# A change to a kernel

A Trainium2 kernel in Tile. Each change is traced through the code before it is run; then its result is given, and at the end why.

## The inputs

From the reference program:

~~~python
D_MODEL = 1024
BATCH = 1
SEQ = 1024
DEPTH = 2
DEC_BATCH = 1
DEC_SEQ = 64
PAST_LEN = 256
CHUNK = 64
N_MIXERS = 2
N_ATTN = (DEPTH + 1) // 2
N_HGRN = DEPTH // 2
N_HEADS = 16
N_KV = 4
HEAD_DIM = 64
GROUP = N_HEADS // N_KV
ROT_DIM = HEAD_DIM // 4
ROPE_THETA = 500000.0
WINDOW = 128
WIN_CHUNKS = WINDOW // CHUNK
Q_DIM = N_HEADS * HEAD_DIM
KV_DIM = N_KV * HEAD_DIM
HG_EXPAND = 128
HG_HEADS = D_MODEL // HG_EXPAND
HG_DK = HG_EXPAND
HG_DV = D_MODEL // HG_HEADS
HG_F = HG_HEADS * HG_DK
D_FF = 4 * D_MODEL
EPS = 1e-5
kernel_name = "hybrid_swa_sink_hgrn2_stream_step"
_drawn_inputs = setup_inputs
def setup_inputs(seed: int = 0) -> dict:
    key = jax.random.key(seed)
    ks = jax.random.split(key, 20)
    f32 = jnp.float32
    def nrm(k, shape, scale):
        return jax.random.normal(k, shape, f32) * scale
    cache_rows = min(WINDOW, PAST_LEN)
    return {
        "x_prompt": nrm(ks[0], (BATCH, SEQ, D_MODEL), 1.0),
        "x_sample": nrm(ks[1], (DEC_BATCH, DEC_SEQ, D_MODEL), 1.0),
        "cache_k": nrm(ks[2], (N_ATTN, DEC_BATCH, cache_rows, N_KV, HEAD_DIM), 1.0),
        "cache_v": nrm(ks[3], (N_ATTN, DEC_BATCH, cache_rows, N_KV, HEAD_DIM), 1.0),
        "state_s": nrm(ks[4], (N_HGRN, DEC_BATCH, HG_HEADS, HG_DK, HG_DV), 0.5),
        "mixer_norm": 1.0 + nrm(ks[5], (DEPTH, D_MODEL), 0.01),
        "mlp_norm": 1.0 + nrm(ks[6], (DEPTH, D_MODEL), 0.01),
        "attn_w_qkv": nrm(ks[7], (N_ATTN, D_MODEL, Q_DIM + 2 * KV_DIM), D_MODEL ** -0.5),
        "attn_w_o": nrm(ks[8], (N_ATTN, Q_DIM, D_MODEL), Q_DIM ** -0.5),
        "attn_sinks": nrm(ks[9], (N_ATTN, N_HEADS), 0.5),
        "hgrn_w_in": nrm(ks[10], (N_HGRN, D_MODEL, 2 * HG_F + 2 * D_MODEL), D_MODEL ** -0.5),
        "hgrn_lb": nrm(ks[11], (N_HGRN, HG_F), 1.0),
        "hgrn_out_norm": 1.0 + nrm(ks[12], (N_HGRN, HG_DV), 0.01),
        "hgrn_w_o": nrm(ks[13], (N_HGRN, D_MODEL, D_MODEL), D_MODEL ** -0.5),
        "mlp_w_up": nrm(ks[14], (DEPTH, D_MODEL, D_FF), D_MODEL ** -0.5),
        "mlp_w_down": nrm(ks[15], (DEPTH, D_FF, D_MODEL), D_FF ** -0.5),
        "final_norm": 1.0 + nrm(ks[16], (D_MODEL,), 0.01),
    }
def setup_inputs(seed=0):
    import zlib
    import numpy as np
    out = dict(_drawn_inputs(seed))
    spreads = {}
    factors = {'state_s': 7.595,
     'mixer_norm': 5.296,
     'mlp_norm': 4.599,
     'attn_sinks': 8.0,
     'hgrn_out_norm': 8.0,
     'final_norm': 5.687}
    for name, (base, spread) in spreads.items():
        noise = np.random.default_rng([zlib.crc32(name.encode()), seed]).standard_normal(out[name].shape)
        drawn = base * np.exp(spread * noise) if base else spread * noise
        out[name] = __import__('jax').numpy.asarray(drawn.astype(out[name].dtype))
    for name, factor in factors.items():
        out[name] = (out[name] * factor).astype(out[name].dtype)
    return out
~~~

## The kernel

This version passes the check below. Parts that the changes do not touch are left out, as marked.

~~~python
import math
from contextlib import ExitStack
import concourse.bass as bass
import concourse.tile as tile
from concourse import mybir
from concourse.masks import make_identity
F32 = mybir.dt.float32
F32R = mybir.dt.float32r
U8 = mybir.dt.uint8
BF16 = mybir.dt.bfloat16
AF = mybir.ActivationFunctionType
ALU = mybir.AluOpType
AX = mybir.AxisListType
PSUM = bass.MemoryType.PSUM
P = 128
D = 1024
KT = D // P
TP = 1024
TS = 64
T = TP + TS
CH64 = ((0, 384), (384, 384), (768, 320))
CH3 = ((0, 364), (364, 362), (726, 362))
CHF = ((0, 416), (416, 416), (832, 256))
NH = 16
NKV = 4
HD = 64
NF = 32
EPS = 1e-5
NLEV = 5
NA = 6
class Trunk:
    def __init__(self, ctx, tc, A, O):
        self.ctx, self.tc, self.nc, self.A, self.O = ctx, tc, tc.nc, A, O
        nc = self.nc
        self.cp = ctx.enter_context(tc.tile_pool(name="const", bufs=1))
        self.wp = ctx.enter_context(tc.tile_pool(name="weights", bufs=2))
        cp = self.cp
        nc.scalar.preload_act_table_set("natural_log_exp_and_others")
        self.mm = ctx.enter_context(tc.tile_pool(name="mm", bufs=3, space=PSUM))
        self.more, self.turn = None, 0
        self.queue = nc.sync
        self.xp = [None] * 4
        self.xh = [cp.tile([P, T], F32R, name=f"xh{k}") for k in range(KT)]
        self.xl = [cp.tile([P, T], F32R, name=f"xl{k}") for k in range(KT)]
        self.ident = cp.tile([P, P], F32, name="ident")
        self.ones = cp.tile([P, P], F32, name="ones")
        self.eps = cp.tile([P, 1], F32, name="eps")
        self.gains = cp.tile([P, 5, KT], F32, name="gains")
        nc.sync.dma_start(self.gains[:], A["gains"])
    def new_norm(self):
        self.due = {0, 1, 2}
        self.ss = self.rstd = self.cp.tile([P, T], F32, name="ss", tag="ss")
    def pair(self, p, dt=F32):
        return self.cp.tile([P, 2, T], dt, name=f"pair{p}", tag=f"pair{p}")
    def x(self, k):
        return self.xp[k // 2][:, k % 2, :]
    def consts(self):
        nc = self.nc
        make_identity(nc, self.ident[:])
        nc.vector.memset(self.ones[:], 1.0)
        nc.vector.memset(self.eps[:], EPS)
    def weight(self, src, n=8, into=None):
        nc = self.nc
        hi, lo = into or (self.wp.tile([P, 8, P], F32R, name=f"w{t}", tag=f"w{t}") for t in ("hi", "lo"))
        for a in range(0, n, 4):
            b = min(4, n - a)
            raw = self.wp.tile([P, 4, P], F32, name="raw", tag="raw", bufs=3)
            self.queue.dma_start(raw[:, :b, :], src[:, a:a + b, :])
            nc.scalar.copy(hi[:, a:a + b, :], raw[:, :b, :])
            nc.vector.tensor_sub(lo[:, a:a + b, :], raw[:, :b, :], hi[:, a:a + b, :].bitcast(F32))
        return [(hi[:, k, :], lo[:, k, :]) for k in range(n)]
    def product(self, w, ins, c, ps=None):
        nc = self.nc
        s, n = self.CH[c]
        ps = ps or self.bank()
        last = len(ins) - 1
        for i, ((wh, wl), (ih, il)) in enumerate(zip(w, ins)):
            nc.tensor.matmul(ps[:, :n], wh, ih[:, s:s + n], start=i == 0, stop=False)
            nc.tensor.matmul(ps[:, :n], wh, il[:, s:s + n], start=False, stop=False)
            nc.tensor.matmul(ps[:, :n], wl, ih[:, s:s + n], start=False, stop=i == last)
        return ps[:, :n], s, n
    def scaled(self, c):
        if c in self.due:
            self.due.remove(c)
            self.norm_scale(c)
    def bank(self):
        self.turn = (self.turn + 1) % 8
        pool = self.more if self.more and self.turn < 5 else self.mm
        return pool.tile([P, 512], F32, name="mm", tag="mm")
    def xin(self):
        return [(self.xh[k], self.xl[k]) for k in range(KT)]
    def scale_part(self, gi, k, c):
        nc = self.nc
        s, n = self.CH[c]
        x = self.x(k)[:, s:s + n]
        g = self.gains[:, gi, k:k + 1]
        nc.scalar.activation(self.xh[k][:, s:s + n], x, AF.Copy, scale=g)
        nc.vector.scalar_tensor_tensor(self.xl[k][:, s:s + n], x, g, self.xh[k][:, s:s + n].bitcast(F32),
                                       ALU.mult, ALU.subtract)
    def square_part(self, k, c, sq=None):
        nc = self.nc
        s, n = self.CH[c]
        x = self.x(k)[:, s:s + n]
        if k == 0:
            nc.scalar.activation(self.ss[:, s:s + n], x, AF.Square)
        else:
            sq = sq or self.small(n, k % 2)
            nc.scalar.activation(sq[:, :n], x, AF.Square)
            return nc.vector.tensor_add(self.ss[:, s:s + n], self.ss[:, s:s + n], sq[:, :n])
    def small(self, n, i):
        if n <= 8:
            return self.wp.tile([P, 8], F32, name="s", tag=f"s{i}", bufs=1)
        if n <= 384:
            return self.wp.tile([P, 384], F32, name="n", tag=f"n{i}", bufs=1)
        return self.big.tile([P, 512], F32, name="m", tag=f"m{i}", bufs=1)
    def inv_root(self, out, ps, n, dim):
        nc = self.nc
        v, y = self.small(n, 0), self.small(n, 1)
        nc.scalar.activation(out, ps, AF.Ln, bias=self.eps[:, 0:1], scale=1.0 / dim)
        nc.vector.tensor_scalar(v[:, :n], ps, 1.0 / dim, EPS, ALU.mult, ALU.add)
        nc.scalar.activation(out, out, AF.Exp, scale=-0.5)
        nc.scalar.activation(y[:, :n], out, AF.Square)
        nc.vector.tensor_mul(y[:, :n], y[:, :n], v[:, :n])
        nc.vector.tensor_scalar(y[:, :n], y[:, :n], -0.5, 1.5, ALU.mult, ALU.add)
        nc.vector.tensor_mul(out, out, y[:, :n])
    def norm_scale(self, c):
        nc = self.nc
        s, n = self.CH[c]
        ps = self.bank()
        nc.tensor.matmul(ps[:, :n], self.ones[:], self.ss[:, s:s + n], start=True, stop=True)
        self.inv_root(self.rstd[:, s:s + n], ps[:, :n], n, D)
    def split(self, k, c):
        nc = self.nc
        s, n = self.CH[c]
        nc.scalar.copy(self.xh[k][:, s:s + n], self.x(k)[:, s:s + n])
        nc.vector.tensor_sub(self.xl[k][:, s:s + n], self.x(k)[:, s:s + n], self.xh[k][:, s:s + n].bitcast(F32))
    def attention(self):
        nc, tc, A, O = self.nc, self.tc, self.A, self.O
        with ExitStack() as ctx:
            ap = ctx.enter_context(tc.tile_pool(name="attn", bufs=1))
            self.CH = CH64
            psA = ctx.enter_context(tc.tile_pool(name="psA", bufs=1, space=PSUM))
            self.xp = [self.pair(p) for p in range(4)]
            self.queue = nc.gpsimd
            wv = [self.weight(A["w_qkv"][0])]
            for c, (s, n) in enumerate(self.CH):
                for h in range(4):
                    nc.sync.dma_start(self.xp[h][:, :, s:s + n], A["x"][:, 2 * h:2 * h + 2, s:s + n])
                if c == 0:
                    wv.append(self.weight(A["w_qkv"][1]))
            self.consts()
            self.new_norm()
            vt = ap.tile([P, 2, T], F32, name="vt", tag="qs", bufs=2)
            ps = []
            for c in range(3):
                for k in range(KT):
                    self.scale_part(0, k, c)
                for t in range(2):
                    b = psA.tile([P, 512], F32, name="v", tag=("sc", "pt")[c - 1], bufs=2) if c else None
                    ps.append(self.product(wv[t], self.xin(), c, b)[0])
            for c in range(3):
                for k in range(KT):
                    self.square_part(k, c, k and ap.tile([P, 384], F32, name="sq", tag=f"t{k % 2}", bufs=3))
            for c, (s, n) in enumerate(self.CH):
                self.scaled(c)
                for t in range(2):
                    nc.vector.tensor_mul(vt[:, t, s:s + n], ps[2 * c + t], self.rstd[:, s:s + n])
            sink = ap.tile([P, 8], F32, name="sink")
            nsink = ap.tile([P, 8], F32, name="nsink")
            nc.sync.dma_start(sink[:], A["sinks"])
            nc.vector.tensor_scalar(nsink[:], sink[:], -1.0, None, ALU.mult)
            tab = self.pair(3)
            cr, sr = tab[:, 0, :], tab[:, 1, :]
            nc.sync.dma_start(tab[:], A["rope"])
            for c, (s, n) in enumerate(self.CH):
                nc.vector.tensor_mul(cr[:, s:s + n], cr[:, s:s + n], self.rstd[:, s:s + n])
                nc.vector.tensor_mul(sr[:, s:s + n], sr[:, s:s + n], self.rstd[:, s:s + n])
            vtok = ap.tile([P, 10, 256], F32, name="vtok")
            nc.vector.memset(vtok[0:64, 9, :], 0.0)
            nc.sync.dma_start(vtok[:, 8, :], A["cache_v"])
            ptts = self.cp.tile([P, T], F32, name="ptts", tag="ss")
            ptts = [ptts[:, 384 * u:384 * u + 384].rearrange("p (n t) -> p n t", t=P) for u in range(2)]
            pbuf = [ap.tile([P, 2, 384], F32, name=f"p{i}") for i in range(2)]
            vone = [ap.tile([P, 2, 64], F32, name=f"vone{i}") for i in range(3)]
            for t in pbuf + vone:
                nc.gpsimd.memset(t[:], 0.0)
            def values(t):
                nc.sync.dma_start(O["v"][t], vt[:, t, TP - 128:T])
                for b in range(0, 9, 4):
                    pt = psA.tile([P, 4, P], F32, name="pt", tag="pt", bufs=2)
                    if b < 8:
                        for i in range(4):
                            nc.tensor.transpose(pt[:, i, :], vt[:, t, (b + i) * P:(b + i + 1) * P], self.ident[:])
                        nc.scalar.copy(vtok[:, b:b + 4, t * P:(t + 1) * P], pt[:])
                    else:
                        nc.tensor.transpose(pt[:, 0, :], vt[:, t, T - P:T], self.ident[:])
                        nc.scalar.copy(vtok[64:, 9, t * P:(t + 1) * P], pt[64:, 0, :])
            kd = [ap.tile([P, 1216], F32, name=f"kd{g}") for g in range(NKV)]
            for g in range(NKV):
                nc.sync.dma_start(kd[g][:, T:], A["cache_k"][g])
            def rope(pa, pb, place):
                wa, wb = self.weight(A["w_qkv"][pa]), self.weight(A["w_qkv"][pb])
                for c in range(3):
                    ps, s, n = self.product(wa, self.xin(), c)
                    t0 = ap.tile([P, 384], F32, name="t0", tag="t0", bufs=3)[:, :n]
                    t1 = ap.tile([P, 384], F32, name="t1", tag="t1", bufs=3)[:, :n]
# ... lines 207 to 210 left out
                    for half, (u, tab_, op) in enumerate(((t0, sr, ALU.subtract), (t1, cr, ALU.add))):
                        t2 = ap.tile([P, 384], F32, name="t2", tag="t2", bufs=2)[:, :n]
# ... lines 213 to 216 left out
            def place_k(half, u, s, n):
                for j in range(NKV):
                    src = u[32 * j:32 * j + 32, :]
                    for r in (32 * half, 64 + 32 * half):
                        (nc.gpsimd if r < 64 else nc.sync).dma_start(kd[j][r:r + 32, s:s + n], src)
                if s + n == T:
                    nc.sync.dma_start(O["k"][half], u[:, TP - 128 - s:n])
            for i, _ in enumerate(rope(2, 3, place_k)):
                if i < 2:
                    values(i)
            def q_group(g, qs):
                qs.append(ap.tile([P, 17, 2, 64], F32, name="qs", tag="qs", bufs=2))
                def place_q(half, u, s, n):
                    for j in range(4):
                        src = u[32 * j:32 * j + 32, :].rearrange("p (c t) -> p c t", t=64)
                        r = 64 * (j // 2) + 32 * half
                        dst = qs[0][r:r + 32, s // 64:(s + n) // 64, j % 2, :]
                        (nc.gpsimd if g == 0 and r >= 64 else nc.sync).dma_start(dst, src)
                yield from rope(4 + 2 * g, 5 + 2 * g, place_q)
            def heads(g, qs):
                o = self.xp[g] = self.pair(g)
                def scores(m):
                    cs = (2 * m, 2 * m + 1) if m < 8 else (16,)
                    ni = len(cs)
                    if m < 8:
                        vo, dv = vone[m % 3], slice(g * 64, g * 64 + 64)
                        nc.gpsimd.tensor_copy(vo[:64, 0, :], vtok[:64, m, dv])
                        if m:
                            nc.gpsimd.tensor_copy(vo[64:, 1, :], vtok[64:, m - 1, dv])
                    nmax = ap.tile([P, 2, 2], F32, name="nmax", tag="nmax", bufs=3)
                    den = ap.tile([P, 2, 2], F32, name="den", tag="den", bufs=3)
                    es = ap.tile([P, 2, 2], F32, name="es", tag="es", bufs=3)
                    ps = [psA.tile([P, 2, 256], F32, name="sc", tag="sc", bufs=2) for u in range(2)]
                    sp = []
                    for i, c in enumerate(cs):
                        w0 = max(0, c - 2)
                        k0, kn = (TP, 192) if c == 16 else (w0 * 64, (c + 1 - w0) * 64)
                        off = 192 if c == 16 else 192 * (i + 1) - kn
                        for u in range(2):
                            r = slice(64 * u, 64 * u + 64)
                            st = qs[0][r, c, :, :].rearrange("p h t -> p (h t)")
                            nc.tensor.matmul(ps[u][:, i, :kn], st, kd[g][r, k0:k0 + kn], start=True, stop=True)
                        sp.append((kn, off))
                    for u in range(2):
                        if m == 0:
                            for i, (kn, _) in enumerate(sp):
                                nc.vector.reduce_max(nmax[:, u, i:i + 1], ps[u][:, i, :kn], axis=AX.X)
                        else:
                            nc.vector.reduce_max(nmax[:, u, :ni], ps[u][:, :ni, :192], axis=AX.X)
                    ns = nsink[:, 2 * g:2 * g + 2].unsqueeze(2).to_broadcast([P, 2, ni])
                    sk = sink[:, 2 * g:2 * g + 2].unsqueeze(2).to_broadcast([P, 2, ni])
                    nc.vector.scalar_tensor_tensor(nmax[:, :, :ni], nmax[:, :, :ni], -0.125, ns, ALU.mult, ALU.min)
                    nc.vector.tensor_add(es[:, :, :ni], nmax[:, :, :ni], sk)
                    pb = pbuf[m % 2]
                    for u in range(2):
                        for i, (kn, off) in enumerate(sp):
                            nc.scalar.activation(pb[:, u, off:off + kn], ps[u][:, i, :kn], AF.Exp,
                                                 bias=nmax[:, u, i:i + 1], scale=0.125,
                                                 accum_out=den[:, u, i:i + 1])
                    nc.scalar.activation(es[:, :, :ni], es[:, :, :ni], AF.Exp)
                    nc.vector.tensor_add(den[:, :, :ni], den[:, :, :ni], es[:, :, :ni])
                    nc.vector.reciprocal(den[:, :, :ni], den[:, :, :ni])
                    return m, cs, ni, 2 * ni, den, pb
                def values_(m, cs, ni, nu, den, pb):
                    kts = range(0 if 0 < m < 8 else 1, 3)
                    for u in range(2):
                        pt = psA.tile([P, 4, P], F32, name="pt", tag="pt", bufs=2)
                        for kt in kts:
                            nc.tensor.transpose(pt[:, kt, :], pb[:, u, kt * P:(kt + 1) * P], self.ident[:])
                        nc.scalar.copy(ptts[u][:, kts[0]:, :], pt[:, kts[0]:3, :])
                    po = psA.tile([P, 2, 2, 128], F32, name="po", tag="po")
                    dv = slice(g * 64, g * 64 + 64)
                    for u in range(2):
                        def term(kt, out, v, start, stop):
                            nc.tensor.matmul(out, ptts[u][:, kt, :], v, start=start, stop=stop)
                        if m == 0:
                            term(1, po[:, 0, u, :64], vone[0][:, 0, :], True, True)
                            term(2, po[:, 1, u, :64], vtok[:, 0, dv], True, True)
                        elif m < 8:
                            term(1, po[:, :, u, :64], vone[m % 3][:], True, False)
                            term(0, po[:, 0, u, :64], vtok[:, m - 1, dv], False, False)
                            term(2, po[:, 1, u, :64], vtok[:, m, dv], False, True)
                        else:
                            term(1, po[:, 0, u, :64], vtok[:, 9, dv], True, False)
                            term(2, po[:, 0, u, :64], vtok[:, 8, dv], False, True)
                    ob = ap.tile([P, 4, 64], F32, name="ob", tag="ob")
                    nc.vector.tensor_tensor(ob[:, :nu, :].rearrange("p (i u) d -> p i u d", u=2), po[:, :ni, :, :64],
                                            den[:, :, :ni].rearrange("p u i -> p i u").unsqueeze(3)
                                            .to_broadcast([P, ni, 2, 64]), ALU.mult)
                    pq = psA.tile([P, 4, 128], F32, name="pq", tag="po")
                    for i in range(ni):
                        nc.tensor.transpose(pq[:, i, :], ob[:, 2 * i:2 * i + 2, :].rearrange("p u d -> p (u d)"),
                                            self.ident[:])
                    for e in range(2):
                        t0 = cs[0] * 64
                        dst = o[:, e, t0:t0 + 64 * ni].rearrange("p (c t) -> p c t", t=64)
                        nc.scalar.copy(dst, pq[:, :ni, e * 64:e * 64 + 64])
                nxt = scores(0)
                for m in range(9):
                    cur, nxt = nxt, scores(m + 1) if m < 8 else None
                    yield
                    values_(*cur)
                    yield
            def drain(g):
                for _ in g:
                    pass
            def mixed(main, fill, num):
                acc = 0.0
                for _ in main:
                    acc += num
                    while acc >= 1.0:
                        acc -= 1.0
                        next(fill, None)
                drain(fill)
            qs = [[] for _ in range(NKV)]
            drain(q_group(0, qs[0]))
            for g in range(3):
# ... lines 334 to 336 left out
            mixed(heads(3, qs[3]), out, 12 / 18)
            self.queue = nc.sync
    def mix_out(self, wa, wb, res, gi):
        nc = self.nc
        def take(p):
            for k in (2 * p, 2 * p + 1):
                for c in range(3):
                    self.split(k, c)
            self.xp[p] = self.pair(p)
            nc.sync.dma_start(self.xp[p][:], res[:, 2 * p:2 * p + 2, :])
        def acc(w, ins, d, c):
            ps, s, n = self.product(w, ins, c)
            nc.vector.tensor_add(self.x(d)[:, s:s + n], self.x(d)[:, s:s + n], ps)
# ... lines 350 to 377 left out
                    self.square_part(k - 1, c)
    def recurrence(self):
        nc, tc, A, O = self.nc, self.tc, self.A, self.O
        with ExitStack() as ctx:
            hp = ctx.enter_context(tc.tile_pool(name="hgrn", bufs=1))
            self.CH = CH64
            pb = ctx.enter_context(tc.tile_pool(name="psB", bufs=4, space=PSUM))
            def bank(shape):
                return pb.tile(shape, F32, name="pb", tag="pb")
            lb = hp.tile([P, 8], F32, name="lb")
            om = hp.tile([P, 8], F32, name="om")
            on = hp.tile([P, 1], F32, name="on")
            masks = hp.tile([P, 512], U8, name="masks")
            reset = hp.tile([P, T], BF16, name="reset")
            mf = hp.tile([P, 512], F32, name="mf", tag="tmp", bufs=2)
            nc.sync.dma_start(mf[:], A["masks"])
            nc.vector.tensor_copy(masks[:], mf[:])
            mlev = [masks[:, 64 * i:64 * i + 64] for i in range(NLEV + 1)]
            mdiag = masks[:, 384:]
            nc.sync.dma_start(on[:], A["out_norm"])
            nc.sync.dma_start(lb[:], A["lb"])
            nc.vector.memset(reset[:], 1.0)
            nc.vector.memset(reset[:].rearrange("p (c t) -> p c t", t=64)[:, :, 0:1], 0.0)
            nc.vector.tensor_sub(om[:], lb[:], lb[:])
            nc.scalar.activation(om[:], om[:], AF.Exp)
            nc.vector.reciprocal(lb[:], om[:])
            nc.vector.tensor_mul(lb[:], lb[:], om[:])
            nc.vector.tensor_sub(lb[:], lb[:], lb[:])
            nc.vector.tensor_scalar(om[:], lb[:], -1.0, 1.0, ALU.mult, ALU.add)
            sct = [hp.tile([P, 9, P], F32, name=f"sct{i}") for i in range(1)]
            for t in sct:
                nc.gpsimd.memset(t[:], 0.0)
            for p in range(4):
                nc.sync.dma_start(self.xd[:, 2 * p:2 * p + 2, :], self.xp[p][:])
                self.xp[p] = None
            def sig(out, z, sign):
                nc.scalar.activation(out, z, AF.Exp, scale=-sign)
                nc.scalar.activation(out, out, AF.Ln, bias=1.0)
                nc.scalar.activation(out, out, AF.Exp, scale=-1.0)
            def proj(piece):
                w = self.weight(A["w_in"][piece])
                z = hp.tile([P, T], F32, name="z", tag="z", bufs=3)
                for c in range(3):
                    ps, s, n = self.product(w, self.xin(), c)
                    self.scaled(c)
                    nc.vector.tensor_mul(z[:, s:s + n], ps, self.rstd[:, s:s + n])
                return z
            def tmp():
                return hp.tile([P, T], F32, name="tmp", tag="tmp", bufs=2)
            def gates(h):
                r = {}
                z = proj(8 + h)
                r["f"] = f = hp.tile([P, T], F32, name="f", tag="f")
                bk = self.pair(3) if h % 2 else hp.tile([P, 2, T], F32, name="bk", tag="bk")
                r["b"], r["kk"] = b, kk = bk[:, 0, :], bk[:, 1, :]
                o_, l_ = om[:, h:h + 1], lb[:, h:h + 1]
                sig(f[:], z[:], 1.0)
                nc.vector.tensor_scalar(f[:], f[:], o_, l_, ALU.mult, ALU.add)
                t = tmp()
                nc.scalar.activation(t[:], f[:], AF.Ln)
                nc.vector.tensor_tensor_scan(b, reset[:], t[:], 0.0, ALU.mult, ALU.add)
                sig(kk, z[:], -1.0)
                nc.vector.tensor_scalar(kk, kk, o_, None, ALU.mult)
                z = proj(h)
                r["q"] = q = hp.tile([P, 9, 192], F32, name="q", tag="q", bufs=2)
# ... lines 443 to 451 left out
                r["v"] = v = hp.tile([P, 9, P], F32, name="v", tag="v", bufs=2)
                for b0 in range(0, 9, 4):
                    pt = pb.tile([P, 4, P], F32, name="pv", tag="pv", bufs=1)
# ... lines 455 to 467 left out
            def mix(h, r):
# ... lines 469 to 523 left out
                eb = hp.tile([P, 17], F32, name="eb", tag="eb", bufs=2)
# ... lines 525 to 546 left out
                kt = hp.tile([P, 9, P], F32, name="kt", tag="kt", bufs=1)
                for b0 in range(0, 9, 4):
# ... lines 549 to 553 left out
                    else:
                        nc.tensor.transpose(pt[:64, 0, :], kd[:, TP:], self.ident[:])
                        nc.scalar.copy(kt[:64, 8, :], pt[:64, 0, :])
                st = hp.tile([P, 11, P], F32, name="st", tag="st", bufs=1)
                nc.sync.dma_start(st[:, 8, :], A["state"][:, h, :])
                for b0 in range(0, 9, 4):
                    pt = bank([P, 4, P])
                    for i in range(4 if b0 < 8 else 1):
                        n = b0 + i
                        rows = slice(0, P) if n < 8 else slice(0, 64)
                        nc.tensor.matmul(pt[:, i, :], kt[rows, n, :], v[rows, n, :], start=True, stop=True)
                    for i in range(4 if b0 < 8 else 1):
                        n = b0 + i
                        if n == 0:
                            nc.scalar.copy(st[:, 1, :], pt[:, 0, :])
                        else:
                            dst = {7: 9, 8: 10}.get(n, n + 1)
                            e = eb[:, 2 * n:2 * n + 1]
                            nc.vector.scalar_tensor_tensor(st[:, dst, :], st[:, n, :], e, pt[:, i, :], ALU.mult, ALU.add)
                nc.sync.dma_start(O["s"][h], st[:, 9:11, :])
                return sc, v, q, st, g
            def tail(h, sc, v, q, st, g):
                p = h // 2
                if h % 2 == 0:
                    self.xp[p] = self.pair(p) if h < 6 else hp.tile([P, 2, T], F32, name="o", tag="bk")
                ov = self.x(h)
                for b0 in range(0, 9, 3):
                    po = bank([P, 3, P])
                    q2 = hp.tile([P, 3], F32, name="hss", tag="hss", bufs=2)
                    rows = P if b0 < 6 else 64
                    if b0 == 6:
                        nc.vector.memset(q2[64:, 2:3], 1.0)
                    for i in range(3):
                        n = b0 + i
                        cn = P if n < 8 else 64
                        r_ = slice(0, cn)
                        nc.tensor.matmul(po[r_, i, :], sc[r_, n, :cn], v[r_, n, :], start=True, stop=n == 0)
                        if n:
                            nc.tensor.matmul(po[r_, i, :], q[:, n, :cn], st[:, n, :],
                                             start=False, stop=True)
                        sq = self.wp.tile([P, 384], F32, name="hsq", tag="n1", bufs=1)[:, :P]
                        nc.scalar.activation(sq[r_, :], po[r_, i, :], AF.Square, accum_out=q2[r_, i:i + 1])
                    rs = hp.tile([P, 3], F32, name="hrs", tag="hrs", bufs=2)
                    self.inv_root(rs[:], q2[:], 3, P)
                    on_ = self.wp.tile([P, 384], F32, name="hon", tag="n0", bufs=1).rearrange("p (n t) -> p n t", t=P)
                    pt = po
                    for i in range(3):
                        n = b0 + i
                        cn = P if n < 8 else 64
                        r_ = slice(0, cn)
                        nc.scalar.activation(on_[r_, i, :], po[r_, i, :], AF.Copy, scale=rs[r_, i:i + 1])
                        nc.tensor.transpose(pt[:, i, :cn], on_[r_, i, :], self.ident[r_, :cn])
                    w = min(384, T - b0 * P)
                    c = slice(b0 * P, b0 * P + w)
                    nc.vector.tensor_mul(ov[:, c], pt[:].rearrange("p n t -> p (n t)")[:, :w], g[:, c])
            for h in range(8):
                r = gates(h)
                tail(h, *mix(h, r))
            for _ in self.mix_out(A["hw_oa"], A["hw_ob"], self.xd, 3):
                pass
    def mlp(self, layer, final):
        nc, tc, A = self.nc, self.tc, self.A
        with ExitStack() as ctx:
            hp = ctx.enter_context(tc.tile_pool(name="mlp", bufs=1))
            self.more, self.turn = ctx.enter_context(tc.tile_pool(name=f"mm{layer}", bufs=5, space=PSUM)), -1
            ctx.callback(setattr, self, "more", None)
            self.CH = CH3
            def up(t):
                w = self.weight(A["w_up"][layer, t])
                r = hp.tile([P, T], F32, name="r", tag="r", bufs=2)
                hh = hp.tile([P, T], F32R, name="hh", tag="hh", bufs=6)
                hl = hp.tile([P, T], F32R, name="hl", tag="hl", bufs=6)
                for c in range(3):
                    ps, s, n = self.product(w, self.xin(), c)
                    y = r[:, s:s + n]
                    self.scaled(c)
                    nc.vector.scalar_tensor_tensor(y, ps, 0.0, self.rstd[:, s:s + n], ALU.max, ALU.mult)
                    nc.scalar.activation(y, y, AF.Square)
                    nc.scalar.copy(hh[:, s:s + n], y)
                    nc.vector.tensor_sub(hl[:, s:s + n], y, hh[:, s:s + n].bitcast(F32))
                return hh, hl
            def down(j, hs, last):
                def acc(w, d, c):
                    ps, s, n = self.product(w, hs, c)
                    nc.vector.tensor_add(self.x(d)[:, s:s + n], self.x(d)[:, s:s + n], ps)
                def normed(c, ks):
                    s, n = self.CH[c]
                    for k in ks:
                        y = hp.tile([P, 416], F32, name="y", tag="y", bufs=6)
                        nc.vector.scalar_tensor_tensor(y[:, :n], self.x(k)[:, s:s + n], self.gains[:, 4, k:k + 1],
                                                       self.rstd[:, s:s + n], ALU.mult, ALU.mult)
                        nc.sync.dma_start(self.O["y"][:, k, s:s + n], y[:, :n])
                if last:
                    self.new_norm()
                def part(dp):
                    return self.weight(A["w_down"][layer, j, dp])
                if last and final:
                    self.CH, self.big = CHF, hp
                    ws = [self.weight(A["w_down"][layer, j, dp],
                                      into=[t[dp][:, :D].rearrange("p (n t) -> p n t", t=P) for t in (self.xh, self.xl)])
                          for dp in range(4)]
                    for c in range(3):
                        s, n = self.CH[c]
                        for dp in range(4):
                            w = ws[dp]
                            for e in range(2):
                                d = 2 * dp + e
                                acc(w[4 * e:4 * e + 4], d, c)
                                done = self.square_part(d, c)
                        self.scaled(c)
                        normed(c, (range(KT), range(3), ())[c])
                    with tc.issue_after(done.ins):
                        normed(1, range(3, KT))
                        normed(2, range(KT))
                    return
                for dp in range(4):
                    w = part(dp)
# ... lines 671 to 690 left out
    def run(self):
        self.attention()
        self.mlp(0, False)
        self.recurrence()
        self.mlp(1, True)
_PERM = list(range(0, 8)) + list(range(16, 40)) + list(range(8, 16)) + list(range(40, 64))
def _masks():
    import numpy as np
    m = np.zeros((P, 512), np.float32)
    s = np.arange(P)
    for lev in range(NLEV + 1):
        h = 32 >> lev
        for c in range(64):
            seg = c // h
            m[:, lev * 64 + c] = (s // (2 * h) == seg) & (s % (2 * h) < h)
    m[:, 384:] = np.eye(P)
    return m
def _rope():
    import numpy as np
    pos = np.concatenate([np.arange(TP), 256 + np.arange(TS)]).astype(np.float32)
    inv = (500000.0 ** (-(np.arange(8, dtype=np.float64) * 2.0) / 16.0)).astype(np.float32)
    ang = (pos[:, None] * inv[None, :]).astype(np.float32).astype(np.float64)
    c = np.ones((32, T), np.float32)
    s = np.zeros((32, T), np.float32)
    c[:8] = np.cos(ang).T
    s[:8] = np.sin(ang).T
    return np.stack([np.tile(c, (4, 1)), np.tile(s, (4, 1))], axis=1)
def _pieces(w, cols):
    import numpy as np
    w = w[:, cols]
    k, n = w.shape
    return np.ascontiguousarray(w.reshape(k // P, P, n // P, P).transpose(2, 1, 0, 3))
def _wo(w):
    import numpy as np
    p = w.reshape(KT, P, KT, P).transpose(2, 1, 0, 3)
    b = p[:NA, :, 6:, :].transpose(1, 0, 2, 3).reshape(P, 2 * NA, P)
    return np.ascontiguousarray(p), np.ascontiguousarray(b)
# ... lines 728 to 761 left out
OUTS = {"y": (P, KT, T), "k": (2, P, 192), "v": (2, P, 192), "s": (8, P, 2, P), "tail": (2, 64, 256)}
# ... lines 763 to 775 left out
def build(tc, A, O, xd):
    nc = tc.nc
    with ExitStack() as ctx:
        t = Trunk(ctx, tc, A, O)
        t.xd = xd
        t.nc.gpsimd.dma_start(O["tail"], A["tail"])
        t.run()
def kernel(**inputs):
# ... lines 784 to 788 left out
    A = {k: nc.dram_tensor("in_" + k, a.shape, mybir.dt.from_np(a.dtype), kind="ExternalInput").ap()
         for k, a in arrays.items()}
    O = {k: nc.dram_tensor("out_" + k, s, F32, kind="ExternalOutput").ap() for k, s in OUTS.items()}
    xd = nc.dram_tensor("x_keep", (P, KT, T), F32, kind="Internal").ap()
# ... lines 793 to 797 left out
~~~

## The check

Each version is built for the chip and then run in the instruction-level simulator with its race detector on. The run must end, and the outputs must be finite and agree with the reference within bounds. A version can fail by a data race, a semaphore race, a deadlock, NaN or inf, wrong values, a read of memory that it has not written, or a refusal by the build. The simulator fills memory that was never written with NaN and refuses most reads of bytes that still belong to an earlier tile. Tile gives a tile its slot at its first write; tiles of one tag take their slots in the order in which the code first writes them, while other ready work may be reordered; a deadlock over slots is found when the kernel is built.

## Change 1, to the kernel above

~~~diff
--- before.py
+++ after.py
@@ -36,8 +36,8 @@
         self.wp = ctx.enter_context(tc.tile_pool(name="weights", bufs=2))
         cp = self.cp
         nc.scalar.preload_act_table_set("natural_log_exp_and_others")
-        self.mm = ctx.enter_context(tc.tile_pool(name="mm", bufs=3, space=PSUM))
-        self.more, self.turn = None, 0
+        self.mm = ctx.enter_context(tc.tile_pool(name="mm", bufs=2, space=PSUM))
+        self.more, self.turn, self.extra = None, 0, 0
         self.queue = nc.sync
         self.xp = [None] * 4
         self.xh = [cp.tile([P, T], F32R, name=f"xh{k}") for k in range(KT)]
@@ -83,9 +83,12 @@
         if c in self.due:
             self.due.remove(c)
             self.norm_scale(c)
+    def add_banks(self, ctx, name, n):
+        self.more, self.turn, self.extra = ctx.enter_context(self.tc.tile_pool(name=name, bufs=n, space=PSUM)), -1, n
+        ctx.callback(setattr, self, "extra", 0)
     def bank(self):
-        self.turn = (self.turn + 1) % 8
-        pool = self.more if self.more and self.turn < 5 else self.mm
+        self.turn = (self.turn + 1) % (2 + self.extra)
+        pool = self.more if self.turn < self.extra else self.mm
         return pool.tile([P, 512], F32, name="mm", tag="mm")
     def xin(self):
         return [(self.xh[k], self.xl[k]) for k in range(KT)]
@@ -156,7 +159,7 @@
                 for k in range(KT):
                     self.scale_part(0, k, c)
                 for t in range(2):
-                    b = psA.tile([P, 512], F32, name="v", tag=("sc", "pt")[c - 1], bufs=2) if c else None
+                    b = psA.tile([P, 512], F32, name="v", tag="sc", bufs=4) if c else None
                     ps.append(self.product(wv[t], self.xin(), c, b)[0])
             for c in range(3):
                 for k in range(KT):
@@ -175,26 +178,27 @@
             for c, (s, n) in enumerate(self.CH):
                 nc.vector.tensor_mul(cr[:, s:s + n], cr[:, s:s + n], self.rstd[:, s:s + n])
                 nc.vector.tensor_mul(sr[:, s:s + n], sr[:, s:s + n], self.rstd[:, s:s + n])
-            vtok = ap.tile([P, 10, 256], F32, name="vtok")
-            nc.vector.memset(vtok[0:64, 9, :], 0.0)
-            nc.sync.dma_start(vtok[:, 8, :], A["cache_v"])
+            vtok = ap.tile([P, 10, NKV, 65], F32, name="vtok")
+            nc.vector.memset(vtok[:, :, :, 64:], 1.0)
+            nc.vector.memset(vtok[0:64, 9, :, :], 0.0)
+            nc.sync.dma_start(vtok[:, 8, :, :64], A["cache_v"].rearrange("p (g d) -> p g d", d=64))
             ptts = self.cp.tile([P, T], F32, name="ptts", tag="ss")
             ptts = [ptts[:, 384 * u:384 * u + 384].rearrange("p (n t) -> p n t", t=P) for u in range(2)]
             pbuf = [ap.tile([P, 2, 384], F32, name=f"p{i}") for i in range(2)]
-            vone = [ap.tile([P, 2, 64], F32, name=f"vone{i}") for i in range(3)]
+            vone = [ap.tile([P, 2, 65], F32, name=f"vone{i}") for i in range(3)]
             for t in pbuf + vone:
                 nc.gpsimd.memset(t[:], 0.0)
             def values(t):
                 nc.sync.dma_start(O["v"][t], vt[:, t, TP - 128:T])
                 for b in range(0, 9, 4):
-                    pt = psA.tile([P, 4, P], F32, name="pt", tag="pt", bufs=2)
+                    pt = psA.tile([P, 4, P], F32, name="pt", tag="pt", bufs=1)
                     if b < 8:
                         for i in range(4):
                             nc.tensor.transpose(pt[:, i, :], vt[:, t, (b + i) * P:(b + i + 1) * P], self.ident[:])
-                        nc.scalar.copy(vtok[:, b:b + 4, t * P:(t + 1) * P], pt[:])
+                        nc.scalar.copy(vtok[:, b:b + 4, 2 * t:2 * t + 2, :64], pt[:].rearrange("p b (h d) -> p b h d", d=64))
                     else:
                         nc.tensor.transpose(pt[:, 0, :], vt[:, t, T - P:T], self.ident[:])
-                        nc.scalar.copy(vtok[64:, 9, t * P:(t + 1) * P], pt[64:, 0, :])
+                        nc.scalar.copy(vtok[64:, 9, 2 * t:2 * t + 2, :64], pt[64:, 0, :].rearrange("p (h d) -> p h d", d=64))
             kd = [ap.tile([P, 1216], F32, name=f"kd{g}") for g in range(NKV)]
             for g in range(NKV):
                 nc.sync.dma_start(kd[g][:, T:], A["cache_k"][g])
@@ -239,14 +243,13 @@
                     cs = (2 * m, 2 * m + 1) if m < 8 else (16,)
                     ni = len(cs)
                     if m < 8:
-                        vo, dv = vone[m % 3], slice(g * 64, g * 64 + 64)
-                        nc.gpsimd.tensor_copy(vo[:64, 0, :], vtok[:64, m, dv])
+                        vo = vone[m % 3]
+                        nc.gpsimd.tensor_copy(vo[:64, 0, :], vtok[:64, m, g, :])
                         if m:
-                            nc.gpsimd.tensor_copy(vo[64:, 1, :], vtok[64:, m - 1, dv])
+                            nc.gpsimd.tensor_copy(vo[64:, 1, :], vtok[64:, m - 1, g, :])
                     nmax = ap.tile([P, 2, 2], F32, name="nmax", tag="nmax", bufs=3)
-                    den = ap.tile([P, 2, 2], F32, name="den", tag="den", bufs=3)
                     es = ap.tile([P, 2, 2], F32, name="es", tag="es", bufs=3)
-                    ps = [psA.tile([P, 2, 256], F32, name="sc", tag="sc", bufs=2) for u in range(2)]
+                    ps = [psA.tile([P, 2, 256], F32, name="sc", tag="sc", bufs=4) for u in range(2)]
                     sp = []
                     for i, c in enumerate(cs):
                         w0 = max(0, c - 2)
@@ -271,38 +274,38 @@
                     for u in range(2):
                         for i, (kn, off) in enumerate(sp):
                             nc.scalar.activation(pb[:, u, off:off + kn], ps[u][:, i, :kn], AF.Exp,
-                                                 bias=nmax[:, u, i:i + 1], scale=0.125,
-                                                 accum_out=den[:, u, i:i + 1])
+                                                 bias=nmax[:, u, i:i + 1], scale=0.125)
                     nc.scalar.activation(es[:, :, :ni], es[:, :, :ni], AF.Exp)
-                    nc.vector.tensor_add(den[:, :, :ni], den[:, :, :ni], es[:, :, :ni])
-                    nc.vector.reciprocal(den[:, :, :ni], den[:, :, :ni])
-                    return m, cs, ni, 2 * ni, den, pb
-                def values_(m, cs, ni, nu, den, pb):
+                    return m, cs, ni, 2 * ni, es, pb
+                def values_(m, cs, ni, nu, es, pb):
                     kts = range(0 if 0 < m < 8 else 1, 3)
                     for u in range(2):
-                        pt = psA.tile([P, 4, P], F32, name="pt", tag="pt", bufs=2)
+                        pt = psA.tile([P, 4, P], F32, name="pt", tag="pt", bufs=1)
                         for kt in kts:
                             nc.tensor.transpose(pt[:, kt, :], pb[:, u, kt * P:(kt + 1) * P], self.ident[:])
                         nc.scalar.copy(ptts[u][:, kts[0]:, :], pt[:, kts[0]:3, :])
                     po = psA.tile([P, 2, 2, 128], F32, name="po", tag="po")
-                    dv = slice(g * 64, g * 64 + 64)
                     for u in range(2):
                         def term(kt, out, v, start, stop):
                             nc.tensor.matmul(out, ptts[u][:, kt, :], v, start=start, stop=stop)
                         if m == 0:
-                            term(1, po[:, 0, u, :64], vone[0][:, 0, :], True, True)
-                            term(2, po[:, 1, u, :64], vtok[:, 0, dv], True, True)
+                            term(1, po[:, 0, u, :65], vone[0][:, 0, :], True, True)
+                            term(2, po[:, 1, u, :65], vtok[:, 0, g, :], True, True)
                         elif m < 8:
-                            term(1, po[:, :, u, :64], vone[m % 3][:], True, False)
-                            term(0, po[:, 0, u, :64], vtok[:, m - 1, dv], False, False)
-                            term(2, po[:, 1, u, :64], vtok[:, m, dv], False, True)
+                            term(1, po[:, :, u, :65], vone[m % 3][:], True, False)
+                            term(0, po[:, 0, u, :65], vtok[:, m - 1, g, :], False, False)
+                            term(2, po[:, 1, u, :65], vtok[:, m, g, :], False, True)
                         else:
-                            term(1, po[:, 0, u, :64], vtok[:, 9, dv], True, False)
-                            term(2, po[:, 0, u, :64], vtok[:, 8, dv], False, True)
+                            term(1, po[:, 0, u, :65], vtok[:, 9, g, :], True, False)
+                            term(2, po[:, 0, u, :65], vtok[:, 8, g, :], False, True)
+                    den = ap.tile([P, 2, 2], F32, name="den", tag="den", bufs=2)
+                    dn = den[:, :ni, :]
+                    nc.vector.tensor_tensor(dn.unsqueeze(3), po[:, :ni, :, 64:65],
+                                            es[:, :, :ni].rearrange("p u i -> p i u").unsqueeze(3), ALU.add)
+                    nc.vector.reciprocal(dn, dn)
                     ob = ap.tile([P, 4, 64], F32, name="ob", tag="ob")
                     nc.vector.tensor_tensor(ob[:, :nu, :].rearrange("p (i u) d -> p i u d", u=2), po[:, :ni, :, :64],
-                                            den[:, :, :ni].rearrange("p u i -> p i u").unsqueeze(3)
-                                            .to_broadcast([P, ni, 2, 64]), ALU.mult)
+                                            dn.unsqueeze(3).to_broadcast([P, ni, 2, 64]), ALU.mult)
                     pq = psA.tile([P, 4, 128], F32, name="pq", tag="po")
                     for i in range(ni):
                         nc.tensor.transpose(pq[:, i, :], ob[:, 2 * i:2 * i + 2, :].rearrange("p u d -> p (u d)"),
@@ -381,6 +384,7 @@
         with ExitStack() as ctx:
             hp = ctx.enter_context(tc.tile_pool(name="hgrn", bufs=1))
             self.CH = CH64
+            self.add_banks(ctx, "mmB", 1)
             pb = ctx.enter_context(tc.tile_pool(name="psB", bufs=4, space=PSUM))
             def bank(shape):
                 return pb.tile(shape, F32, name="pb", tag="pb")
@@ -615,8 +619,7 @@
         nc, tc, A = self.nc, self.tc, self.A
         with ExitStack() as ctx:
             hp = ctx.enter_context(tc.tile_pool(name="mlp", bufs=1))
-            self.more, self.turn = ctx.enter_context(tc.tile_pool(name=f"mm{layer}", bufs=5, space=PSUM)), -1
-            ctx.callback(setattr, self, "more", None)
+            self.add_banks(ctx, f"mm{layer}", 6)
             self.CH = CH3
             def up(t):
                 w = self.weight(A["w_up"][layer, t])
~~~

### Trace

1. The hunks, in order.
   - `__init__`: pool `mm` goes from 3 to 2 PSUM banks, and `self.extra = 0` is new.
   - `add_banks`/`bank`: the rotation is taken over `2 + self.extra`, and `more` serves turns below `extra`.
   - Value projection in `attention`: the tiles for c=1 and c=2 all use tag `sc` with bufs=4, instead of two on `sc` and two on `pt`.
   - `vtok` becomes [P,10,4,65] with a ones column, and `vone` becomes [P,2,65].
   - `values`: tag `pt` drops to bufs=1, and the copies are re-viewed per head.
   - `scores`: tag `sc` goes to bufs=4, and `den` and `accum_out` disappear.
   - `values_`: `pt` has bufs=1, the matmuls are 65 wide, and `den` is built from column 64 of `po`.
   - `recurrence`: one extra bank through `add_banks(ctx, "mmB", 1)`.
   - `mlp`: six extra banks.

2. Bank totals. Attention holds `mm` 2 + `sc` 4 + `pt` 1 + `po` 1 = 8. Recurrence holds `mm` 2 + `mmB` 1 + `pb` 4 + `pv` 1 = 8. The MLP holds 2 + 6 = 8. Each tile is one 2 KiB bank, and the Trainium skill gives 8 banks per partition, so space is exactly filled.

3. `bank` by hand. In attention `extra` is 0, so `turn` runs 1, 0, 1, 0, and `self.turn < 0` is never true; every call goes to `mm`. In the MLP `extra` is 6 and `turn` starts at -1: turns 0 to 5 take `more`, 6 and 7 take `mm`. In recurrence turn 0 takes `mmB`, and 1 and 2 take `mm`. After an exit the callback sets `extra` to 0, so the closed pool left in `self.more` is not chosen. The selection is sound.

4. Who holds the `mm` slots at the start of attention? The loop is
   `b = psA.tile([P, 512], F32, name="v", tag="sc", bufs=4) if c else None` followed by `ps.append(self.product(wv[t], self.xin(), c, b)[0])`.
   - c=0, t=0: `b` is None, so `ps = ps or self.bank()` gives `mm` tile number 1.
   - c=0, t=1: `bank()` gives `mm` tile number 2.
   - c=1, t=0 and 1: `sc` tiles 1 and 2.
   - c=2, t=0 and 1: `sc` tiles 3 and 4.

   All six products stay referenced in the list `ps`. Both `mm` slots and all four `sc` slots are occupied.

5. When are those two `mm` tiles read for the last time? The only readers are in the later loop:
   `self.scaled(c)` and then `nc.vector.tensor_mul(vt[:, t, s:s + n], ps[2 * c + t], self.rstd[:, s:s + n])`.
   For c=0 these read `ps[0]` and `ps[1]` together with `rstd[:, 0:384]`. `square_part` between the loops takes no bank: for k=0 it writes `ss`, and for k>0 it uses SBUF `sq` tiles tagged `t0`/`t1`. `scale_part` reads only `x` and `gains`.

6. Does `self.scaled(0)` need a bank of its own? `new_norm()` has set `self.due = {0, 1, 2}`, and nothing printed before has removed 0: `product` does not call `scaled`. So `norm_scale(0)` runs:
   `ps = self.bank()`, then `nc.tensor.matmul(ps[:, :n], self.ones[:], self.ss[:, s:s + n], start=True, stop=True)`, then `self.inv_root(self.rstd[:, s:s + n], ps[:, :n], n, D)`.
   By step 3 this `bank()` is the third tile of tag `mm` in a pool with bufs=2. With the earlier bufs=3 it had a third slot; that slot is the one removed.

7. The cycle, followed once round.
   - `mm` tile 3 gets its slot at its first write, the ones matmul, once tile 1 is released. Tile 2's slot is no escape, since its release has the same condition.
   - Tile 1 is released after its last reader, `tensor_mul(vt[:, 0, 0:384], ps[0], rstd[:, 0:384])`.
   - That multiply needs the normalised `rstd[:, 0:384]`, written by `inv_root`: its Ln, Exp and final `tensor_mul`.
   - `inv_root` reads tile 3, which has not been written.

   Could the multiply legitimately run early on the raw `ss` bytes? `rstd` and `ss` are one tile, and the multiply is traced after `inv_root` writes those columns, so it depends on the new values. Could another schedule free a slot? The other ready work, such as rope tables, cache loads and memsets, releases no `mm` tile, and the rope products ask for `mm` tiles 6 and later, which come after this one in tag order. No schedule opens the cycle.

8. Remaining places: the ones column. `memset(vtok[:, :, :, 64:], 1.0)` precedes `memset(vtok[0:64, 9, :, :], 0.0)`, so block 9 has ones only in rows 64 to 127, beside the values copied there. The cache DMA and `values` write columns 0 to 63 only. For m=0, `vone[0][:64, 0]` carries the ones and its rows 64 onward stay zero. For a middle m=4, rows 0 to 63 of half 0 and rows 64 to 127 of half 1 carry ones, while the two later terms add the full blocks 3 and 4. For m=8, blocks 9 and 8 cover 64 + 128 keys. Column 64 is therefore the exponent sum that `accum_out` used to give.

9. The accumulation flags. For 0 < m < 8, `term(1, po[:, :, u, :65], ..., True, False)` writes 2 × 65 columns of one bank, and the later terms, without `start`, fall on those same columns. For u=1 the start clears the bank's bits, but u=0's group has already finished, and its data survives. By the Trainium skill's PSUM rules this gives correct sums.

10. New operands. The `den` add reads PSUM `po` and SBUF `es`, which is a single PSUM input on the vector engine; the `ob` multiply reads PSUM `po` and SBUF `den`, again a single one. The GpSimd copies read `vtok` and write `vone`, both SBUF. `po` column 64 is written by every branch before its read. `vtok` grows from 10240 to 10400 bytes per partition, and `vone` by 8 bytes per tile. These close without a fault.

11. With `pt` at one slot, `values_` writes it by transposes and the scalar copy frees it before the next u; no tile depends on a later one. `sc` with four slots lets two score steps be live, and each frees after its Exp reads.

12. Weighing. The layout, the denominators and the bank totals hold. The slot cycle of steps 4 to 7 is certain on every order and lies wholly in printed lines; the left-out lines do not enter it. It arises when slots are allocated at build time, before any value is computed. The forecast is a deadlock over pool `mm` at the first `norm_scale`.

Verdict before the run: it deadlocks (chance of passing: 3 in 100).

### Result

The version deadlocked.

~~~text
DeadlockException: Deadlock detected!
Tile mm_401 (needed by I-402, InstMatmult from kernel.py::133) is waiting for a slot of tag 'mm' (without tag= or offset=, a tile's tag is its name) of pool 'mm' (bufs=2); all of that tag's slots are held by mm_153, mm_178.
Tile whi_758 (needed by I-762, InstTensorCopy from kernel.py::69) is waiting for a slot of tag 'whi' (without tag= or offset=, a tile's tag is its name) of pool 'weights' (bufs=2); all of that tag's slots are held by whi_475, whi_485.
Tile raw_774 (needed by I-775, InstDMACopy from kernel.py::68) is waiting for a slot of tag 'raw' (without tag= or offset=, a tile's tag is its name) of pool 'weights' (bufs=3); all of that tag's slots are held by raw_760, raw_764, raw_770.
If the tiles on a line above must be live at the same time, raise bufs= for their tag or give some of them another tag.
  line 796, in kernel: with tile.TileContext(nc, schedule_with_timeline_sim=True) as tc:
~~~

## Trying a fix

Steps 4 to 7 found this fault. Tile mm_401 is the ones matmul's tile in norm_scale(0); mm_153 and mm_178 are the two c=0 value products, holding both slots of bufs=2. The whi and raw lines name later weights queued behind it. One product must leave mm; po is idle then.

~~~diff
--- before.py
+++ after.py
@@ -160,5 +160,8 @@
                     self.scale_part(0, k, c)
                 for t in range(2):
-                    b = psA.tile([P, 512], F32, name="v", tag="sc", bufs=4) if c else None
+                    if c:
+                        b = psA.tile([P, 512], F32, name="v", tag="sc", bufs=4)
+                    else:
+                        b = psA.tile([P, 512], F32, name="v", tag="po") if t else None
                     ps.append(self.product(wv[t], self.xin(), c, b)[0])
             for c in range(3):
~~~

With one product on po, mm holds one product and norm_scale(0) takes the other slot; its multiply can then run and later norms reuse released slots. The po product is read before the first heads tile needs that slot. Eight banks remain the total. The risks are that left-out lines of mix_out or rope hold more than two mm tiles, or that the slightly wider vtok and vone exceed SBUF; both look unlikely beside a certain cure of the printed cycle. Chance of passing: 86 in 100.

The patched version passed the check.

The run confirms that the cycle is gone and that no second fault stood behind it; the patched version was not run on a chip. It shows that the wider `vtok` and `vone` fit in SBUF, but it tests no hunk alone. The patch cures the fault and keeps the whole change; `po` is merely taken until its product is read. "One product must leave mm" is too strong: `norm_scale` could instead take the idle `pt` bank.

## Why change 1 failed

The rule that decides the case comes from the check's text and the message: a tile takes a slot at its first write, and the slot stays held until its tile is released, here after its last reader. Before the change, `bufs=3` left the ones matmul a slot of its own beside the two products kept in the list `ps`.

On a chip. The build stops while the instructions are being ordered, so no program exists and nothing reaches a chip.

The trace in hindsight. The forecast was right, and by the real cause. Steps 4 to 7 decided it.

Recounted: banks 2 + 4 + 1 + 1, 2 + 1 + 4 + 1 and 2 + 6 each give 8; `vtok` goes from 10240 to 10400 bytes; each `vone` tile grows by 8. The `mm` numbering of the failing version also holds: 1 and 2 for values, 3 to 5 for `norm_scale`, 6 onward for `rope`. One detail of step 5 is wrong: `scale_part` reads not only `x` and `gains` but also `self.xh[k]`, in its `scalar_tensor_tensor`. It takes no bank, so the cycle is unchanged. Steps 4 to 7 rest on printed lines alone; the recurrence total in step 2 counts only the tags that are printed.

The first run stopped at build, so it says nothing of the values in steps 8 and 9; the patched version, which keeps that code, passed.

To carry over. When a change cuts the `bufs` of a pool or a tag, count the tiles kept live for a later reader. Check whether that reader, or work that it depends on, needs one more tile of the same tag before they can be released, and whether a slot is left for it.
